# A change to a kernel

A Trainium2 kernel in raw Bass. Each change is traced through the code before it is run; then its result is given, and at the end why.

## The inputs

From the reference program:

~~~python
D_MODEL = 1024
BATCH = 1
SEQ = 512
DEPTH = 2
DEC_BATCH = 1
DEC_SEQ = 32
PAST_LEN = 256
CHUNK = 64
HEAD_DIM = 64
N_HEADS_A = 8
N_HEADS_B = 8
WIDTH_A = N_HEADS_A * HEAD_DIM
WIDTH_B = N_HEADS_B * HEAD_DIM
MIX_WIDTH = WIDTH_A + WIDTH_B
IDX_HEADS = 8
IDX_DIM = 64
TOPK_MAX = 256
Q_BLOCK = 128
N_BUCKETS = 32
T5_MAX_DISTANCE = 128
D_FF = 2816
CONV_WIDTH = 3
EPS = 1e-6
PROJ_SPLITS = (WIDTH_A, WIDTH_A, WIDTH_A, WIDTH_B, WIDTH_B, WIDTH_B, IDX_HEADS * IDX_DIM, IDX_DIM, IDX_HEADS)
PROJ_WIDTH = 3 * WIDTH_A + 3 * WIDTH_B + IDX_HEADS * IDX_DIM + IDX_DIM + IDX_HEADS
kernel_name = "hybrid_stickbreaking_dsa_convffn_step"
_drawn_inputs = setup_inputs
def setup_inputs(seed: int = 0) -> dict:
    key = jax.random.key(seed)
    ks = jax.random.split(key, 20)
    f32 = jnp.float32
    nrm = lambda k, shape, s=1.0: jax.random.normal(k, shape, f32) * s
    return {
        "x_prompt": nrm(ks[0], (BATCH, SEQ, D_MODEL)),
        "x_sample": nrm(ks[1], (DEC_BATCH, DEC_SEQ, D_MODEL)),
        "cache_a_k": nrm(ks[2], (DEPTH, DEC_BATCH, PAST_LEN, N_HEADS_A, HEAD_DIM)),
        "cache_a_v": nrm(ks[3], (DEPTH, DEC_BATCH, PAST_LEN, N_HEADS_A, HEAD_DIM)),
        "cache_b_k": nrm(ks[4], (DEPTH, DEC_BATCH, PAST_LEN, N_HEADS_B, HEAD_DIM)),
        "cache_b_v": nrm(ks[5], (DEPTH, DEC_BATCH, PAST_LEN, N_HEADS_B, HEAD_DIM)),
        "cache_idx_k": nrm(ks[6], (DEPTH, DEC_BATCH, PAST_LEN, IDX_DIM)),
        "state_ffn_conv": nrm(ks[7], (DEPTH, DEC_BATCH, CONV_WIDTH - 1, 2 * D_FF)),
        "rel_bias": nrm(ks[8], (N_BUCKETS, N_HEADS_B), 0.5),
        "norm1": 1.0 + nrm(ks[9], (DEPTH, D_MODEL), 0.01),
        "w_in": nrm(ks[10], (DEPTH, D_MODEL, PROJ_WIDTH), D_MODEL ** -0.5),
        "q_norm": 1.0 + nrm(ks[11], (DEPTH, HEAD_DIM), 0.01),
        "k_norm": 1.0 + nrm(ks[12], (DEPTH, HEAD_DIM), 0.01),
        "w_out": nrm(ks[13], (DEPTH, MIX_WIDTH, D_MODEL), MIX_WIDTH ** -0.5),
        "norm2": 1.0 + nrm(ks[14], (DEPTH, D_MODEL), 0.01),
        "w_up": nrm(ks[15], (DEPTH, D_MODEL, 2 * D_FF), D_MODEL ** -0.5),
        "conv_w": nrm(ks[16], (DEPTH, CONV_WIDTH, 2 * D_FF), CONV_WIDTH ** -0.5),
        "conv_b": nrm(ks[17], (DEPTH, 2 * D_FF), 0.01),
        "w_down": nrm(ks[18], (DEPTH, D_FF, D_MODEL), D_FF ** -0.5),
    }
def setup_inputs(seed=0):
    import zlib
    import numpy as np
    out = dict(_drawn_inputs(seed))
    spreads = {}
    factors = {'q_norm': 8.0, 'k_norm': 6.074, 'norm2': 3.924, 'conv_b': 4.445}
    for name, (base, spread) in spreads.items():
        noise = np.random.default_rng([zlib.crc32(name.encode()), seed]).standard_normal(out[name].shape)
        drawn = base * np.exp(spread * noise) if base else spread * noise
        out[name] = __import__('jax').numpy.asarray(drawn.astype(out[name].dtype))
    for name, factor in factors.items():
        out[name] = (out[name] * factor).astype(out[name].dtype)
    return out
~~~

## The kernel

This version passes the check below. Parts that the changes do not touch are left out, as marked.

~~~python
from contextlib import ExitStack
import math
import numpy as np
import concourse.bass as bass
from concourse import mybir
F32 = mybir.dt.float32
F32R = mybir.dt.float32r
BF16 = mybir.dt.bfloat16
ALU = mybir.AluOpType
ACT = mybir.ActivationFunctionType
P = 128
DM, SEQ, DEPTH, DEC, PAST = 1024, 512, 2, 32, 256
CHUNK, HD, NH, IDX_HEADS = 64, 64, 8, 8
DFF = 2816
EPS = 1e-6
N_BUCKETS, T5_MAX = 32, 128
TOK = SEQ + DEC
HALF = TOK // 2
KT = DM // P
PAIRS = NH // 2
QB = SEQ // P
KS = PAST + DEC
# ... lines 23 to 25 left out
FT = DFF // P
PARTS = [8, 8, FT - 16]
# ... lines 28 to 32 left out
LINE = 640
# ... lines 34 to 38 left out
def t5_bucket_of(rel):
    half, exact = N_BUCKETS // 2, N_BUCKETS // 4
# ... lines 41 to 58 left out
class Events:
    def __init__(self, sem, keys, by=1):
        self.sem = sem
        self.nth = {k: (i + 1) * by for i, k in enumerate(keys)}
        assert len(self.nth) == len(keys) and keys
        self.per_layer = len(keys) * by
    def at(self, layer, key, this_layer=True):
# ... lines 66 to 105 stand in the diff
    extra[n - 1] += [("G", "wo", 0, 0)]
    extra[n] += [("G", "wo", 1, 0)]
    s = []
    for i in range(n + 2):
        if i <= n:
            s += [("BL", i)]
        s += extra[i]
        if i >= 3 and B_TILES[i - 3][1] == QB - 1:
            s += [("BV", B_TILES[i - 3][0])]
        if i >= 2:
# ... lines 116 to 125 stand in the diff
    s += product("iq", 0) + [("E", "iq", 0), ("T", "ik", 0)]
    for p in range(1, PAIRS):
        s += product("iq", p) + [("IDX", p - 1), ("E", "iq", p)]
    pend = [("IDX", PAIRS - 1)]
# ... lines 130 to 155 stand in the diff
            s += product("ua", f + j)
            if f + j == 0:
                s += [("R", 2, KT - 2), ("R", 2, KT - 1), ("Y", "R", 2), ("M", "R", 2)]
            s += [("E", "ua", f + j)] + product("ug", f + j) + [("E", "ug", f + j), ("F", f + j)]
        for m in range(KT):
            s += product("wd", part * KT + m) + [("E", "wd", part * KT + m)]
# ... lines 162 to 167 stand in the diff
        if st[0] == "G" and st[3] == 1:
            assert units[n] == (st[1], st[2])
            if n + 2 < nu:
                out.append(("C", n + 2))
# ... lines 172 to 180 left out
def trunk(nc, io, out):
    units, steps = schedule()
# ... lines 183 to 190 left out
    with ctx:
        def sb(name, shape, dt=F32):
            return ctx.enter_context(nc.sbuf_tensor(name, shape, dt))
        def sem(name):
            return ctx.enter_context(nc.semaphore(name))
# ... lines 196 to 198 left out
        with ExitStack() as early:
            def eb(name, shape, dt=F32):
                return early.enter_context(nc.sbuf_tensor(name, shape, dt))
# ... lines 202 to 205 left out
        with ExitStack() as pro:
            x_nat = pro.enter_context(nc.sbuf_tensor("x_nat", [P, QB, DM], F32))
            xs_nat = pro.enter_context(nc.sbuf_tensor("xs_nat", [DEC, DM], F32))
# ... lines 209 to 215 left out
        q_pad = sb("q_pad", [P, 2, 2, TOK])
        k_t = sb("k_t", [P, 2, TOK])
        ik_t = sb("ik_t", [P, TOK])
        iks_t = sb("iks_t", [P, KS])
        q_smp = sb("q_smp", [P, PAIRS, 2, DEC])
# ... lines 221 to 232 left out
        rstd = sb("rstd", [P, TOK])
        va = sb("va", [P, TOK])
        vb = sb("vb", [P, TOK])
        sq = sb("sq", [P, 2, TOK])
        nraw = sb("nraw", [P, TOK])
# ... lines 238 to 253 left out
        a_ps = [ctx.enter_context(nc.psum_tensor(f"a_ps{i}", [P, 512], F32)) for i in range(4)]
# ... lines 255 to 257 left out
        def ev(name, keys, by=1):
            return Events(sem(name), keys, by)
# ... lines 260 to 262 left out
        g_full = ev("g_full", ends)
        g_free = [ev(f"g_free{i}", [u for n, u in enumerate(uses) if n % 2 == i]) for i in range(2)]
        par_in = ev("par_in", ["p"], 16 * 7)
        cache_in = {k: ev("cache_in_" + k, ["k"], 32 if k == "i" else 16) for k in "abi"}
        vcache_in = {k: ev("vcache_in_" + k, ["v"], 16) for k in "ab"}
        x_split = ev("x_split", [("X", i, j) for i in (1, 2) for j in range(KT)])
# ... lines 269 to 275 stand in the diff
        r_done = ev("r_done", norms)
        e_done = ev("e_done", [st for st in steps if st[0] == "E"])
        t_done = ev("t_done", [st for st in steps if st[0] == "T"])
        rows_out = ev("rows_out", [("ik",)] + [(n, p) for n in ("ak", "bk") for p in range(PAIRS)], 32)
# ... lines 280 to 299 left out
        o_full = ev("o_full", [("a", h) for h in heads] + [("a", "s")] + [("b", h) for h in heads] + [("b", "s")])
# ... lines 301 to 334 left out
        def halves(ap):
# ... lines 336 to 343 left out
        def unit_source(l, n):
            kind, i = units[n]
            if kind in ("wo",):
                src = io["w_out"][l][:, i * P:(i + 1) * P]
            elif kind == "ua":
                src = io["w_up"][l][:, i * P:(i + 1) * P]
            elif kind == "ug":
                src = io["w_up"][l][:, DFF + i * P:DFF + (i + 1) * P]
            elif kind == "wd":
                part, m = divmod(i, KT)
                r0 = sum(PARTS[:part]) * P
                src = io["w_down"][l][r0:r0 + PARTS[part] * P, m * P:(m + 1) * P]
            else:
                W = NH * HD
                at = {"aq": 0, "ak": W, "av": 2 * W, "bq": 3 * W, "bk": 4 * W, "bv": 5 * W, "iq": 6 * W, "ik": 7 * W}[kind]
                w = HD + IDX_HEADS if kind == "ik" else P
# ... lines 360 to 371 stand in the diff
        def w_view(t, c):
            off = [0, 512, 1024, 512 + COLS[1]][c]
# ... lines 374 to 378 left out
        def prob_f(j):
            return prob[:].rearrange("p a b -> p (a b)")[:, 0:TOK] if j % 2 == 0 else nraw[:]
        sq_keys = list(sq_done.nth)
# ... lines 382 to 389 stand in the diff
            eng.sem_inc(g_free[use_no[key] % 2].sem, 1)
        def g_free_now(eng, l, key):
# ... lines 392 to 408 left out
        def f_place(f):
            part = 0
# ... lines 411 to 414 left out
        def v_product(pe, l, w, h):
            p = h // 2
            if h == 0:
                pe.wait_ge(t_done.sem, t_done.at(l, ("T", w + "v", PAIRS - 1)))
# ... lines 419 to 424 left out
        def user_done(eng, l, kind, p, now=True):
# ... lines 426 to 442 left out
        def k_free(eng, l, kind, p):
            same, m = ring_before(k_use.index((kind, p)), len(k_use), 2)
            user_done(eng, l, *k_use[m], now=same)
# ... lines 446 to 463 left out
        def o_evac(dve, l, w, h):
            dve.wait_ge(o_full.sem, o_full.at(l, (w, h)))
            if (w, h) == ("a", 0):
                dve.wait_ge(g_full.sem, g_full.last(l, ("G", "wd", 3 * KT - 1)))
            t0 = 0 if w == "a" else PAIRS
            if h == "s":
                for e in range(2):
                    r = slice(e * HD, (e + 1) * HD)
                    src = a_ps[3][r, 0:PAIRS * 64].rearrange("p (t e q) -> p t e q", t=PAIRS, e=2)[:, :, e, :]
# ... lines 473 to 480 left out
        def _(sp):
# ... lines 482 to 494 left out
            for h in range(NH):
                src = bass.AP(t.tensor, h * LINE, [[1, P], [1, SEQ]])
                sp.dma_start(strip[:, h, :], src).then_inc(pro_line, 16)
                src = bass.AP(t.tensor, h * LINE + REL0 - PAST - (DEC - 1), [[1, DEC], [1, KS]])
                g, r = divmod(h, 4)
                sp.dma_start(bias_s[(3 - r) * DEC:(4 - r) * DEC, g, :], src).then_inc(pro_line, 16)
            with sp.Fori(0, DEPTH) as l:
                for st in steps:
# ... lines 503 to 511 left out
                        sp.wait_ge(g_full.sem, g_full.last(l, ("G", "wd", 3 * KT - 1)))
# ... lines 513 to 521 left out
                    elif k in ("kc", "kci"):
# ... lines 523 to 530 left out
                        if w == "i":
                            src = io["cache_idx_k"][l][0].rearrange("(t p) d -> p t d", p=P)
                            for e in range(2):
                                sp.dma_start(cache[:, :, e * HD:(e + 1) * HD], src).then_inc(cache_in["i"].sem, 16)
                        else:
                            src = io["cache_a_k" if w == "a" else "cache_b_k"][l][0].rearrange("(t p) h d -> p t (h d)", p=P)
# ... lines 537 to 539 left out
                            src = io["cache_a_v" if w == "a" else "cache_b_v"][l][0].rearrange("(t p) h d -> p t (h d)", p=P)
# ... lines 541 to 563 left out
                    elif k == "tail":
                        sp.wait_ge(tail_nat_done.sem, tail_nat_done.at(l, "t"))
                        sp.sem_inc(spacer, 1)
                        for j in range(4):
                            dst = out["p_conv" if j < 2 else "s_conv"][l][j % 2].rearrange("(f p) -> f p", p=P)
# ... lines 569 to 576 left out
        def _(act):
# ... lines 578 to 584 left out
            with act.Fori(0, DEPTH) as l:
                act.preload_act_table_set("natural_log_exp_and_others")
                for st in steps:
                    k = st[0]
                    if k == "C":
# ... lines 590 to 593 left out
                        act.wait_ge(g_full.sem, g_full.at(l, ("G", *units[m]), same))
                        act.activation(w_hi[:, n % SPLIT, 0:kt, 0:c], raw[:, n % RAW, 0:kt, 0:c], ACT.Copy).then_inc(hi_done.sem, 1)
                    elif k == "X":
# ... lines 597 to 599 left out
                        if which == 1:
                            act.wait_ge(x_new.sem, x_new.last(l, ("wd", 2 * KT + j)))
                        else:
                            act.wait_ge(x_new.sem, x_new.at(l, ("wo", j)))
                        if which == 1:
                            act.wait_ge(g_full.sem, g_full.last(l, ("G", "ug", FT - 1)))
                        else:
                            act.wait_ge(g_full.sem, g_full.at(l, ("G", "bk", PAIRS - 1)))
                        if j >= 2:
                            act.wait_ge(x_split.sem, x_split.at(l, ("X", which, j - 2)))
                        elif which == 2:
                            act.wait_ge(x_split.sem, x_split.at(l, ("X", 1, KT - 2 + j)))
                        else:
                            act.wait_ge(x_split.sem, x_split.last(l, ("X", 2, KT - 2 + j)))
                        act.activation(prob_f(j), x_t[:, j, :], ACT.Copy, scale=gains[:, which - 1, j:j + 1])
                        act.drain()
                        act.activation(h_hi[:, j, :], prob_f(j), ACT.Copy).then_inc(xg_done.sem, 1)
# ... lines 617 to 628 stand in the diff
                    elif k == "T":
                        kind, p = st[1], st[2]
                        act.wait_ge(g_full.sem, g_full.at(l, st))
                        g = gslot(st)
                        if kind in ("av", "bv"):
                            cols = slice(p * P, (p + 1) * P)
# ... lines 635 to 643 stand in the diff
                            ins = act.activation(vs_nat[kind[0]][0:DEC, 2, cols], g[0:DEC, 1, 0:P], ACT.Copy)
                            act.drain()
                            freed(act, st)
                            act.sem_inc(t_done.sem, 1)
                        else:
# ... lines 649 to 657 left out
                            act.drain()
                            freed(act, st)
                            act.sem_inc(t_done.sem, 1)
                    elif k == "IDX":
                        for e in range(2):
                            for b in range(1, IB):
# ... lines 664 to 668 left out
                                act.activation(prob[0:nq, i % 2, 0:w], a_ps[i % 4][0:nq, 0:w], ACT.Relu).then_inc(i_relu.sem, 1)
                    elif k == "AZ":
                        h = st[1]
                        for j, (o, w) in enumerate(ZB):
                            act.wait_ge(a_min.sem, a_min.at(l, (h, j)))
                            act.activation(work[:, o:o + w], work[:, o:o + w], ACT.Exp)
                            act.drain()
                            act.activation(work[:, o:o + w], work[:, o:o + w], ACT.Ln, bias=one_c[:, 0:1]).then_inc(a_ln.sem, 1)
                    elif k == "AW":
                        h = st[1]
                        act.wait_ge(as_full.sem, as_full.at(l, h))
                        act.wait_ge(o_full.sem, o_full.at(l, ("a", h - 1) if h else ("b", "s"), h > 0))
                        if h == 0:
                            act.wait_ge(a_prod.sem, a_prod.last(l, FT - 1))
# ... lines 683 to 694 stand in the diff
                        act.activation(wts[0:DEC, 512:768], a_ps[1][0:DEC, 0:256], ACT.Exp).then_inc(a_w.sem, 1)
                    elif k == "BX":
                        i = st[1]
# ... lines 698 to 702 left out
                    elif k == "BT":
                        t = btiles[st[1]]
                        act.wait_ge(bt_full.sem, bt_full.at(l, t))
                        if t[0] == "s":
                            act.activation(wts[:, t[1] * 384:t[1] * 384 + 256], a_ps[2][:, 0:256], ACT.Copy)
                            act.activation(wts[0:DEC, t[1] * 384 + 256:t[1] * 384 + 384], a_ps[2][0:DEC, 256:384], ACT.Copy).then_inc(bt_out.sem, 1)
                        else:
                            b = t[1]
                            n = min(b + 1, QB - 1)
                            dst = wts[:].rearrange("p (c q) -> p c q", q=P)[:, b:b + 3 * (n - 1) + 1:3, :]
# ... lines 713 to 716 left out
                    elif k == "O":
                        j = st[1]
                        act.wait_ge(o_out.sem, o_out.at(l, ("a" if j < PAIRS else "b", "s")))
# ... lines 720 to 734 left out
                    elif k == "F":
                        f = st[1]
                        act.wait_ge(c_done.sem, c_done.at(l, ("ug", f)))
                        act.activation(cbuf["ug"], cbuf["ug"], ACT.Silu).then_inc(silu.sem, 1)
                        act.wait_ge(a_prod.sem, a_prod.at(l, f))
                        part, j = f_place(f)
                        if j == 0:
                            if part:
                                act.wait_ge(g_full.sem, g_full.at(l, ("G", "wd", part * KT - 1)))
                            else:
                                act.wait_ge(g_full.sem, g_full.at(l, ("G", "wo", KT - 1)))
# ... lines 746 to 757 left out
        def _(pe):
# ... lines 759 to 778 left out
            with pe.Fori(0, DEPTH) as l:
                for st in steps:
# ... lines 781 to 786 left out
                    if k == "G":
# ... lines 788 to 796 left out
                                pe.wait_ge(x_split.sem, x_split.at(l, ("X", 1, j)))
                            if (kind, i) == ("ua", 0):
                                pe.wait_ge(x_split.sem, x_split.at(l, ("X", 2, j)))
# ... lines 800 to 814 left out
                        if st[3] == 1:
                            mm.then_inc(g_full.sem, 1)
                    elif k == "par":
# ... lines 818 to 820 left out
                        mm.then_inc(g_full.sem, 1)
                    elif k == "kc":
# ... lines 823 to 826 left out
                        mm.then_inc(g_full.sem, 1)
                    elif k == "kci":
# ... lines 829 to 831 left out
                        mm.then_inc(g_full.sem, 1)
                    elif k == "R":
                        _, which, j = st
                        if j == 0 and which == 1:
                            pe.wait_ge(v_done.sem, v_done.last(l, ("R", 2)))
                        if j == 0 and which == 2:
                            pe.wait_ge(b_exp.sem, b_exp.at(l, btiles[-1]))
                        pe.wait_ge(sq_done.sem, sq_done.at(l, st))
                        for a in range(2):
# ... lines 841 to 846 stand in the diff
                        mm.then_inc(g_full.sem, 1)
                    elif k == "T":
                        kind, p = st[1], st[2]
                        if kind == "bk":
                            pe.wait_ge(r_done.sem, r_done.at(l, ("bk", p)))
                            pe.sem_inc(spacer, 1)
                        else:
# ... lines 854 to 860 stand in the diff
                    elif k == "tail":
                        pe.wait_ge(e_done.sem, e_done.at(l, ("E", "ug", FT - 1)))
# ... lines 863 to 865 left out
                        mm.then_inc(g_full.sem, 1)
                    elif k == "IDX":
                        p = st[1]
                        pe.wait_ge(e_done.sem, e_done.at(l, ("E", "iq", p)))
                        if p == 0:
# ... lines 871 to 873 left out
                            pe.wait_ge(v_done.sem, v_done.at(l, ("R", 1)))
                        for e in range(2):
                            for b in range(1, IB):
# ... lines 877 to 882 left out
                                pe.matmul(a_ps[i % 4][0:nq, 0:w], q_pad[:, q_slot("iq", p), e, q0:q0 + nq], keys, start=True, stop=True).then_inc(i_full.sem, 1)
                    elif k == "AZ":
                        h = st[1]
                        p, e = divmod(h, 2)
                        pe.wait_ge(e_done.sem, e_done.at(l, ("E", "ak", p)))
# ... lines 888 to 904 left out
                        mm.then_inc(as_full.sem, 1)
                    elif k == "AW":
# ... lines 907 to 918 stand in the diff
                                    pe.matmul(zs[kb][:, p * 64:(p + 1) * 64], ks_t["a"][:, p, kb * P:kb * P + w], q_smp[:, p, :, :],
                                              start=(p == 0 and kb != 1), stop=False, skip_group_check=True)
# ... lines 921 to 926 stand in the diff
                            pe.matmul(zs[0], neg_ones, sps[1], start=False, stop=False, skip_group_check=True)
                            pe.matmul(zs[0], neg_ones[0:DEC, :], sps[2], start=False, stop=False, skip_group_check=True)
                            pe.matmul(zs[1], neg_tri, sps[1], start=False, stop=False, skip_group_check=True)
                            pe.matmul(zs[1], neg_ones[0:DEC, :], sps[2], start=False, stop=True, skip_group_check=True)
                            pe.matmul(zs[2], neg_tri[0:DEC, 0:DEC], sps[2], start=False, stop=True, skip_group_check=True).then_inc(as_full.sem, 1)
                            pe.wait_ge(a_w.sem, a_w.at(l, "s"))
                            pe.wait_ge(o_out.sem, o_out.at(l, ("a", NH - 1)))
# ... lines 934 to 938 left out
                            mm.then_inc(o_full.sem, 1)
# ... lines 940 to 961 left out
                                pe.wait_ge(r_done.sem, r_done.at(l, ("bk", p)))
# ... lines 963 to 1000 left out
        def _(dve):
# ... lines 1002 to 1022 left out
            with dve.Fori(0, DEPTH) as l:
                topk = topk_rounds(dve, l)
                for st in steps:
# ... lines 1026 to 1033 left out
                    elif k == "kc":
                        dve.wait_ge(g_full.sem, g_full.at(l, st))
                        dve.wait_ge(o_full.sem, o_full.last(l, (st[1], "s")))
# ... lines 1037 to 1039 left out
                        dve.drain()
                        dve.sem_inc(kc_done.sem, 1)
                        freed(dve, st)
                    elif k == "kci":
                        dve.wait_ge(g_full.sem, g_full.at(l, st))
                        dve.wait_ge(i_full.sem, i_full.last(l, itiles[-1]))
                        dve.tensor_copy(iks_t[:, 0:PAST], gslot(st)[:, 0, 0:PAST])
                        dve.drain()
                        dve.sem_inc(kc_done.sem, 1)
                        freed(dve, st)
                    elif k == "N" or k == "R" and st[2] == KT - 1:
                        if k == "N":
                            dve.wait_ge(g_full.sem, g_full.at(l, st))
                            dve.tensor_scalar(halves(va[:]), gview(st), 1.0 / HD, EPS, ALU.mult, ALU.add)
                        else:
                            dve.wait_ge(r_full.sem, r_full.at(l, st))
                            for a in range(2):
                                dve.tensor_scalar(va[:, a * HALF:(a + 1) * HALF], a_ps[a][:, 0:HALF], 1.0 / DM, EPS, ALU.mult, ALU.add)
                        dve.drain()
                        dve.sem_inc(v_done.sem, 1)
                        if k == "N":
# ... lines 1061 to 1076 stand in the diff
                                q_free(dve, l, "bq", p)
                                for e in range(2):
# ... lines 1079 to 1089 stand in the diff
                                dve.drain()
                                dve.tensor_copy(ks_t["b"][:, p, PAST:KS], k_t[:, k_slot("bk", p), SEQ:TOK])
                        dve.drain()
                        dve.sem_inc(r_done.sem, 1)
                    elif k == "E":
                        kind, p = st[1], st[2]
                        dve.wait_ge(g_full.sem, g_full.at(l, ("G", kind, p)))
                        g = gview(("G", kind, p))
                        if kind in ("iq", "aq"):
# ... lines 1099 to 1102 left out
                            if kind == "aq":
                                dve.drain()
                                if p == 0:
                                    dve.wait_ge(o_full.sem, o_full.last(l, ("b", "s")))
                                for e in range(2):
# ... lines 1108 to 1116 stand in the diff
                                dve.wait_ge(i_full.sem, i_full.last(l, itiles[-1]))
                                dve.wait_ge(kc_done.sem, kc_done.at(l, "i"))
                                dve.tensor_copy(ik_t[0:HD, :], dst[0:HD, :])
                                dve.tensor_copy(iks_t[0:HD, PAST:KS], dst[0:HD, SEQ:TOK])
# ... lines 1121 to 1126 stand in the diff
                            dve.tensor_tensor(halves(x_t[:, m, :]), halves(x_t[:, m, :]), g, ALU.add)
                        else:
                            col = p if kind == "ua" else FT + p
                            u = ubuf[kind]
                            if p == 0:
                                dve.wait_ge(r_done.sem, r_done.at(l, ("R", 2)))
# ... lines 1133 to 1140 left out
                            dve.drain()
                            dve.tensor_copy(tails[:, 0:2, col:col + 1].rearrange("p a b -> p (a b)"), u[:, SEQ:SEQ + 2])
                            dve.tensor_copy(tails[:, 2:4, col:col + 1].rearrange("p a b -> p (a b)"), u[:, U - 2:U])
                        dve.drain()
# ... lines 1145 to 1148 left out
                        if kind in ("ua", "ug"):
                            dve.wait_ge(c_tap.sem, c_tap.at(l, (kind, p)))
                            c = cbuf[kind]
                            for tap in (1, 0):
                                dve.scalar_tensor_tensor(c, u[:, tap:tap + U - 2], par[:, tap, col:col + 1], c, ALU.mult, ALU.add)
                                dve.drain()
                            dve.sem_inc(c_done.sem, 1)
                    elif k == "F":
                        f = st[1]
                        dve.wait_ge(silu.sem, silu.at(l, f))
                        dve.tensor_tensor(cbuf["ua"], cbuf["ua"], cbuf["ug"], ALU.mult)
                        dve.drain()
                        dve.sem_inc(a_prod.sem, 1)
                        part, j = f_place(f)
# ... lines 1163 to 1167 left out
                    elif k == "IDX":
                        for e in range(2):
                            for b in range(1, IB):
# ... lines 1171 to 1175 left out
                                if h == 0 and b == 1:
                                    dve.wait_ge(t_done.sem, t_done.at(l, ("T", "ik", 0)))
                                    dve.wait_ge(g_full.sem, g_full.last(l, ("G", "wd", 3 * KT - 1)))
                                dst = score_of(b)
# ... lines 1180 to 1183 left out
                                dve.drain()
# ... lines 1185 to 1189 left out
                    elif k == "AZ":
# ... lines 1191 to 1193 left out
                            dve.wait_ge(as_full.sem, as_full.at(l, h - 1))
                        else:
# ... lines 1196 to 1205 stand in the diff
                        for j, (r, o, w, z) in enumerate(views):
                            dve.tensor_scalar(work[0:r, o:o + w], z[0:r, 0:w], ZCAP, None, ALU.min).then_inc(a_min.sem, 1)
# ... lines 1208 to 1213 stand in the diff
                    elif k == "BL":
                        i = st[1]
                        if i < len(btiles):
# ... lines 1217 to 1227 left out
                            dve.drain()
                            dve.tensor_scalar(stat[:, i % 4, 1:2], stat[:, i % 4, 0:1], -1.0, None, ALU.mult).then_inc(b_max.sem, 1)
# ... lines 1230 to 1239 left out
            for i in range(QB + 1):
                r = P if i < QB else DEC
                dve.wait_ge(y_full, i + 1)
                dst = x_nat[:, i, :] if i < QB else xs_nat[:]
# ... lines 1244 to 1274 left out
def kernel(**inputs):
# ... lines 1276 to 1286 left out
    for name, a in data.items():
        arrays["in_" + name] = a
        io[name] = nc.dram_tensor("in_" + name, a.shape, mybir.dt.from_np(a.dtype), kind="ExternalInput").ap()
# ... lines 1290 to 1302 left out
~~~

## The check

Each version is built for the chip and then run in the instruction-level simulator with its race detector on. The run must end, and the outputs must be finite and agree with the reference within bounds. A version can fail by a data race, a semaphore race, a deadlock, NaN or inf, wrong values, a read of memory that it has not written, or a refusal by the build. The simulator fills memory that was never written with NaN and refuses most reads of bytes that still belong to an earlier tile.

## Change 1, to the kernel above

~~~diff
--- before.py
+++ after.py
@@ -66,40 +66,51 @@
         return layer * self.per_layer + (self.per_layer * this_layer + self.nth[key])
     def last(self, layer, key):
         return layer * self.per_layer + self.nth[key]
-def units_of_layer():
-    u = [("ik", 0)]
-    u += [("iq", p) for p in range(PAIRS)]
-    u += [("av", p) for p in range(PAIRS)]
-    for p in range(PAIRS):
-        u += [("aq", p), ("ak", p)]
-    u += [("bv", p) for p in range(PAIRS)]
-    for p in range(PAIRS):
-        u += [("bq", p), ("bk", p)]
-    u += [("wo", m) for m in range(KT)]
-    f = 0
-    for part, n in enumerate(PARTS):
-        for j in range(n):
-            u += [("ua", f + j), ("ug", f + j)]
-        u += [("wd", part * KT + m) for m in range(KT)]
-        f += n
-    return u
 def product(kind, i):
     return [("G", kind, i, 0), ("G", kind, i, 1)]
 B_TILES = [(h, b) for h in range(NH) for b in range(QB)] + [("s", 0), ("s", 1)]
+def a_phase():
+    fill = [("aq", 1), ("ak", 1), ("aq", 2), ("ak", 2), ("aq", 3), ("ak", 3), ("bv", 0), ("bv", 1), ("bv", 2)]
+    halves = [half for u in fill for half in product(*u)]
+    turn = [("T", "ak", 0)]
+    def take():
+        half = halves.pop(0)
+        if half[3] == 0:
+            return [half]
+        unit = half[1:3]
+        if unit[0] in ("ak", "bv"):
+            turn.append(("T", *unit))
+        return [half, ("E", *unit)]
+    def turned():
+        return [turn.pop(0)] if turn else []
+    s = []
+    for h in range(NH - 2):
+        s += [("AZ", h)] + take() + turned() + take() + [("AP", h), ("TOPK", 2), ("AS", h)]
+        s += take() + [("AW", h), ("TOPK", 2)] + turned()
+    assert not halves and not turn
+    bq, bk, bv = product("bq", 0), product("bk", 0), product("bv", 3)
+    s += [("AZ", 6), bq[0], bq[1], ("E", "bq", 0), ("S", "bq", 0), ("AP", 6), ("TOPK", 1), ("AS", 6)]
+    s += [("N", "bq", 0), ("Y", "bq", 0), bk[0], ("AW", 6), ("AZ", 7), ("M", "bq", 0), bk[1], ("E", "bk", 0), ("S", "bk", 0)]
+    s += [bv[0], ("AP", 7), ("TOPK", 1), ("AS", 7), ("N", "bk", 0), ("Y", "bk", 0), bv[1], ("AW", 7), ("M", "bk", 0)]
+    s += [("ASZ",), ("E", "bv", 3), ("T", "bv", 3), ("T", "bk", 0), ("TOPK", 2), ("ASS",), ("TOPK", 99)]
+    return s
 def b_phase():
     extra = {i: [] for i in range(len(B_TILES) + 2)}
+    late = {i: [] for i in range(len(B_TILES) + 2)}
     for p in range(1, PAIRS):
         i = 8 * (p - 1)
         halves = product("bq", p)
         extra[i] += [halves[0]]
-        extra[i + 1] += [halves[1], ("E", "bq", p)]
-        extra[i + 2] += [("N", "bq", p)]
+        extra[i + 1] += [halves[1], ("E", "bq", p), ("S", "bq", p)]
+        late[i + 2] += [("N", "bq", p)]
         halves = product("bk", p)
-        extra[i + 3] += [("Y", "bq", p), halves[0]]
-        extra[i + 4] += [("M", "bq", p), halves[1], ("E", "bk", p)]
-        extra[i + 5] += [("N", "bk", p)]
-        extra[i + 6] += [("Y", "bk", p), ("M", "bk", p)]
-        extra[i + 7] += [("T", "bk", p)]
+        extra[i + 3] += [halves[0], ("Y", "bq", p)]
+        late[i + 3] += [("M", "bq", p)]
+        extra[i + 4] += [halves[1], ("E", "bk", p), ("S", "bk", p)]
+        late[i + 5] += [("N", "bk", p)]
+        extra[i + 6] += [("Y", "bk", p)]
+        late[i + 6] += [("M", "bk", p)]
+        late[i + 7] += [("T", "bk", p)]
     n = len(B_TILES)
     for j in range(KT // 2):
         extra[25 + j] += [("O", j)]
@@ -116,10 +127,10 @@
             s += [("BT", i - 2)]
         if i < n:
             s += [("BX", i)]
+        s += late[i]
     s += [("BV", "s")]
     return s
 def schedule():
-    units = units_of_layer()
     s = [("par",), ("kc", "a"), ("kc", "b"), ("kci",)]
     s += [("X", 1, j) for j in range(KT)]
     s += product("ik", 0) + [("R", 1, j) for j in range(KT)] + [("Y", "R", 1), ("M", "R", 1), ("E", "ik", 0)]
@@ -130,26 +141,14 @@
     for p in range(PAIRS):
         s += product("av", p) + pend + [("E", "av", p)]
         pend = [("T", "av", p)]
-    s += [("TOPK", 6)]
-    for p in range(PAIRS):
-        s += product("aq", p) + pend + [("E", "aq", p)]
-        if p:
-            s += [("AS", 2 * p - 2), ("AW", 2 * p - 2), ("AZ", 2 * p - 1)]
-        s += [("TOPK", 4)] + product("ak", p) + [("E", "ak", p)]
-        if p:
-            s += [("AS", 2 * p - 1), ("AW", 2 * p - 1)]
-        s += [("TOPK", 4), ("AZ", 2 * p), ("T", "ak", p)]
-        pend = []
-    s += product("bv", 0) + [("E", "bv", 0), ("AS", 6), ("AW", 6), ("AZ", 7), ("TOPK", 6)] + product("bv", 1)
-    s += [("AS", 7), ("AW", 7), ("T", "bv", 0), ("E", "bv", 1), ("ASMP",), ("TOPK", 6), ("T", "bv", 1)]
-    s += product("bv", 2) + [("E", "bv", 2), ("TOPK", 6)] + product("bv", 3) + [("T", "bv", 2), ("E", "bv", 3), ("TOPK", 6)]
-    s += product("bq", 0) + [("T", "bv", 3), ("E", "bq", 0), ("N", "bq", 0), ("Y", "bq", 0), ("TOPK", 4), ("M", "bq", 0)]
-    s += product("bk", 0) + [("E", "bk", 0), ("N", "bk", 0), ("Y", "bk", 0), ("M", "bk", 0), ("TOPK", 99), ("T", "bk", 0)]
+    s += product("aq", 0) + pend + [("E", "aq", 0), ("TOPK", 3)] + product("ak", 0) + [("E", "ak", 0), ("TOPK", 1)]
+    s += a_phase()
     s += b_phase()
     s += [("O", j) for j in range(KT // 2, KT)]
     s += [("G", "wo", 0, 1), ("E", "wo", 0), ("X", 2, 0), ("G", "wo", 1, 1), ("E", "wo", 1), ("X", 2, 1)]
     for m in range(2, KT):
-        s += product("wo", m) + [("R", 2, m - 2), ("E", "wo", m), ("X", 2, m)]
+        halves = product("wo", m)
+        s += [halves[0], ("R", 2, m - 2), halves[1], ("E", "wo", m), ("X", 2, m)]
     f = 0
     for part, n in enumerate(PARTS):
         for j in range(n):
@@ -162,6 +161,7 @@
         f += n
     s += [("tail",)]
     out, n = [("L", 0), ("L", 1), ("C", 0), ("L", 2), ("C", 1), ("L", 3)], 0
+    units = [st[1:3] for st in s if st[0] == "G" and st[3] == 1]
     nu = len(units)
     for st in s:
         out.append(st)
@@ -269,7 +269,7 @@
         x_new = ev("x_new", [("wo", m) for m in range(KT)] + [("wd", m) for m in range(3 * KT)])
         xg_done = ev("xg_done", [("X", i, j) for i in (1, 2) for j in range(KT)])
         norms = [("R", 1)] + [(k, 0) for k in ("bq", "bk")] + [(k, p) for p in range(1, PAIRS) for k in ("bq", "bk")] + [("R", 2)]
-        sq_done = ev("sq_done", [st for st in steps if st[0] in ("R", "N")])
+        sq_done = ev("sq_done", [st for st in steps if st[0] in ("R", "S")])
         r_full = ev("r_full", [("R", 1, j) for j in range(KT)] + [("R", 2, j) for j in range(KT)])
         v_done = ev("v_done", norms)
         y_done = ev("y_done", norms)
@@ -360,12 +360,15 @@
                 src = io["w_in"][l][:, at + i * P:at + i * P + w]
             return src.rearrange("(k p) c -> p k c", p=P)
         q_use = [("iq", p) for p in range(PAIRS)] + [("aq", p) for p in range(PAIRS)] + [("bq", p) for p in range(PAIRS)]
-        k_use = [("ik", 0)] + [("av", p) for p in range(PAIRS)] + [("ak", p) for p in range(PAIRS)] \
-            + [("bv", p) for p in range(PAIRS)] + [("bk", p) for p in range(PAIRS)]
+        k_use = [("ik", 0)] + [("ak", p) for p in range(PAIRS)] + [("bk", p) for p in range(PAIRS)]
         def q_slot(kind, p):
             return q_use.index((kind, p)) % 2
         def k_slot(kind, p):
             return k_use.index((kind, p)) % 2
+        def rows_source(kind, p):
+            if kind in ("av", "bv"):
+                return (nraw, vb)[p % 2][:]
+            return k_t[:, k_slot(kind, p), :]
         def z_view(c):
             bank, off = [(0, 0), (1, 0), (2, 0), (1, COLS[1])][c]
             return a_ps[bank][:, off:off + COLS[c]]
@@ -382,8 +385,10 @@
         def before_sq(act, l, key):
             i = sq_keys.index(key)
             prev = sq_keys[i - 2]
-            e = r_full if prev[0] == "R" else g_full
-            act.wait_ge(e.sem, e.at(l, prev, i >= 2))
+            if prev[0] == "R":
+                act.wait_ge(r_full.sem, r_full.at(l, prev, i >= 2))
+            else:
+                act.wait_ge(g_full.sem, g_full.at(l, ("N", *prev[1:]), i >= 2))
         def sq_slot(key):
             return sq[:, sq_keys.index(key) % 2, :]
         def freed(eng, key):
@@ -617,12 +622,14 @@
                     elif k == "R":
                         before_sq(act, l, st)
                         act.activation(sq_slot(st), x_t[:, st[2], :], ACT.Square).then_inc(sq_done.sem, 1)
-                    elif k == "N":
+                    elif k == "S":
                         act.wait_ge(e_done.sem, e_done.at(l, ("E", st[1], st[2])))
                         before_sq(act, l, st)
                         act.activation(sq_slot(st), nraw[:], ACT.Square).then_inc(sq_done.sem, 1)
                     elif k == "Y":
                         act.wait_ge(v_done.sem, v_done.at(l, st[1:]))
+                        if st[1] == "bq" and st[2] < 2:
+                            act.wait_ge(g_full.sem, g_full.at(l, ("T", "bv", (1, 3)[st[2]])))
                         act.activation(vb[:], va[:], ACT.Ln)
                         act.drain()
                         act.activation(vb[:], vb[:], ACT.Exp, scale=-0.5).then_inc(y_done.sem, 1)
@@ -635,9 +642,9 @@
                             if p == 0 and kind == "av":
                                 act.wait_ge(g_full.sem, g_full.last(l, ("G", "wd", 3 * KT - 1)))
                                 act.wait_ge(v_out.sem, v_out.last(l, "b"))
-                            if p == 0 and kind == "bv":
+                            if kind == "bv":
+                                act.wait_ge(o_full.sem, o_full.at(l, ("a", 2 * p + 1)))
                                 act.wait_ge(v_out.sem, v_out.at(l, "a"))
-                                act.wait_ge(o_full.sem, o_full.at(l, ("a", NH - 1)))
                             act.activation(v_nat[:, :, cols], g[:, 0, :].rearrange("p (t c) -> p t c", t=QB), ACT.Copy)
                             if p == 0:
                                 act.wait_ge(o_full.sem, o_full.last(l, (kind[0], "s")))
@@ -683,12 +690,13 @@
                         for j, (o, w) in enumerate(ZB):
                             ins = act.activation(wts[:, o:o + w], a_ps[j][:, 0:w], ACT.Exp)
                         ins.then_inc(a_w.sem, 1)
-                    elif k == "ASMP":
+                    elif k == "ASZ":
                         for j, (r, o, w) in enumerate(((P, 0, 512), (DEC, 512, 256))):
                             act.wait_ge(a_min.sem, a_min.at(l, ("s", j)))
                             act.activation(work[0:r, o:o + w], work[0:r, o:o + w], ACT.Exp)
                             act.drain()
                             act.activation(work[0:r, o:o + w], work[0:r, o:o + w], ACT.Ln, bias=one_c[0:r, 0:1]).then_inc(a_ln.sem, 1)
+                    elif k == "ASS":
                         act.wait_ge(as_full.sem, as_full.at(l, "s"))
                         act.wait_ge(o_full.sem, o_full.at(l, ("a", NH - 1)))
                         act.activation(wts[:, 0:512], a_ps[0][:, 0:512], ACT.Exp)
@@ -841,6 +849,7 @@
                             mm = pe.matmul(a_ps[a][:, 0:HALF], ones, sq_slot(st)[:, a * HALF:(a + 1) * HALF], start=(j == 0), stop=(j == KT - 1))
                         mm.then_inc(r_full.sem, 1)
                     elif k == "N":
+                        st = ("S", *st[1:])
                         pe.wait_ge(sq_done.sem, sq_done.at(l, st))
                         for a in range(2):
                             mm = pe.matmul(g[:, a, 0:HALF], head_ones, sq_slot(st)[:, a * HALF:(a + 1) * HALF], start=True, stop=True)
@@ -854,7 +863,7 @@
                             pe.wait_ge(e_done.sem, e_done.at(l, ("E", kind, p)))
                             pe.sem_inc(spacer, 1)
                         c = HD + IDX_HEADS if kind == "ik" else P
-                        src = k_t[0:c, k_slot(kind, p), :]
+                        src = rows_source(kind, p)[0:c]
                         for t in range(QB):
                             pe.transpose(g[:, 0, t * P:t * P + c], src[:, t * P:(t + 1) * P], ident[0:c, 0:c])
                         pe.transpose(g[0:DEC, 1, 0:c], src[:, SEQ:TOK], ident[0:c, 0:c]).then_inc(g_full.sem, 1)
@@ -907,12 +916,12 @@
                         h = st[1]
                         pe.wait_ge(a_w.sem, a_w.at(l, h))
                         v_product(pe, l, "a", h)
-                    elif k == "ASMP":
-                        if True:
+                    elif k in ("ASZ", "ASS"):
+                        zs = [a_ps[0][:, 0:256], a_ps[0][:, 256:512], a_ps[1][0:DEC, 0:256]]
+                        if k == "ASZ":
                             pe.wait_ge(a_w.sem, a_w.at(l, NH - 1))
                             pe.wait_ge(kc_done.sem, kc_done.at(l, "a"))
                             pe.wait_ge(vcache_in["a"].sem, vcache_in["a"].at(l, "v"))
-                            zs = [a_ps[0][:, 0:256], a_ps[0][:, 256:512], a_ps[1][0:DEC, 0:256]]
                             for kb in range(SKB):
                                 for p in range(PAIRS):
                                     w = P if kb < 2 else DEC
@@ -921,6 +930,7 @@
                             for h in range(NH):
                                 mm = pe.matmul(zs[2][:, h * DEC:(h + 1) * DEC], ident_b[0:DEC, 0:DEC], causal_b[0:DEC, 0:DEC], start=False, stop=False, skip_group_check=True)
                             mm.then_inc(az_full.sem, 1)
+                        else:
                             pe.wait_ge(a_sp.sem, a_sp.at(l, ("s", 1)))
                             sps = [work[:, 0:256], work[:, 256:512], work[0:DEC, 512:768]]
                             pe.matmul(zs[0], neg_tri, sps[0], start=False, stop=False, skip_group_check=True)
@@ -1061,16 +1071,14 @@
                             freed(dve, st)
                     elif k == "M":
                         dve.wait_ge(y_done.sem, y_done.at(l, st[1:]))
-                        dve.tensor_tensor(va[:], va[:], vb[:], ALU.mult)
+                        dve.scalar_tensor_tensor(va[:], va[:], -0.5, vb[:], ALU.mult, ALU.mult)
                         dve.drain()
                         dve.tensor_tensor(va[:], va[:], vb[:], ALU.mult)
                         dve.drain()
-                        dve.tensor_scalar(va[:], va[:], -0.5, 1.5, ALU.mult, ALU.add)
-                        dve.drain()
                         if st[1] == "R":
-                            dve.tensor_tensor(rstd[:], va[:], vb[:], ALU.mult)
-                        else:
-                            dve.tensor_tensor(vb[:], va[:], vb[:], ALU.mult)
+                            dve.scalar_tensor_tensor(rstd[:], va[:], 1.5, vb[:], ALU.add, ALU.mult)
+                        else:
+                            dve.scalar_tensor_tensor(vb[:], va[:], 1.5, vb[:], ALU.add, ALU.mult)
                             dve.drain()
                             kind, p = st[1], st[2]
                             if kind == "bq":
@@ -1079,11 +1087,12 @@
                                     r = slice(e * HD, (e + 1) * HD)
                                     dve.scalar_tensor_tensor(q_pad[r, q_slot("bq", p), e, :], nraw[r, :], qk_gain[r, 0:1], vb[r, :], ALU.mult, ALU.mult)
                                 dve.drain()
-                                if p == 0:
+                                if p == 1:
                                     dve.wait_ge(o_full.sem, o_full.at(l, ("a", "s")))
-                                for e in range(2):
-                                    r = slice(e * HD, (e + 1) * HD)
-                                    dve.tensor_copy(q_smp[r, p, e, :], q_pad[r, q_slot("bq", p), e, SEQ:TOK])
+                                for pair in (range(2) if p == 1 else [p] if p else []):
+                                    for e in range(2):
+                                        r = slice(e * HD, (e + 1) * HD)
+                                        dve.tensor_copy(q_smp[r, pair, e, :], q_pad[r, q_slot("bq", pair), e, SEQ:TOK])
                             else:
                                 k_free(dve, l, "bk", p)
                                 dve.scalar_tensor_tensor(k_t[:, k_slot("bk", p), :], nraw[:], qk_gain[:, 1:2], vb[:], ALU.mult, ALU.mult)
@@ -1108,9 +1117,16 @@
                                     r = slice(e * HD, (e + 1) * HD)
                                     dve.tensor_copy(q_smp[r, p, e, :], q_pad[r, q_slot(kind, p), e, SEQ:TOK])
                         elif kind in ("ik", "av", "bv", "ak"):
-                            k_free(dve, l, kind, p)
+                            if kind in ("ik", "ak"):
+                                k_free(dve, l, kind, p)
+                            elif p >= 2:
+                                dve.wait_ge(g_full.sem, g_full.at(l, ("T", kind, p - 2)))
+                            elif kind == "av":
+                                dve.wait_ge(x_split.sem, x_split.at(l, ("X", 1, KT - 1)))
+                            else:
+                                dve.wait_ge(g_full.sem, g_full.at(l, ("T", "av", PAIRS - 2 + p)))
                             c = HD + IDX_HEADS if kind == "ik" else P
-                            dst = k_t[0:c, k_slot(kind, p), :]
+                            dst = rows_source(kind, p)[0:c]
                             dve.tensor_tensor(halves(dst), gview(("G", kind, p), c), halves(rstd[0:c, :]), ALU.mult)
                             dve.drain()
                             if kind == "ik":
@@ -1121,6 +1137,10 @@
                             if kind == "ak":
                                 dve.tensor_copy(ks_t["a"][:, p, PAST:KS], dst[:, SEQ:TOK])
                         elif kind in ("bq", "bk"):
+                            if (kind, p) == ("bq", 0):
+                                dve.wait_ge(g_full.sem, g_full.at(l, ("T", "bv", 2)))
+                            else:
+                                dve.wait_ge(sq_done.sem, sq_done.at(l, sq_keys[sq_keys.index(("S", kind, p)) - 1]))
                             dve.tensor_tensor(halves(nraw[:]), g, halves(rstd[:]), ALU.mult)
                         elif kind in ("wo", "wd"):
                             m = p % KT
@@ -1196,10 +1216,12 @@
                             dve.wait_ge(c_done.sem, c_done.last(l, ("ug", FT - 1)))
                         for j, (o, w) in enumerate(ZB):
                             dve.tensor_scalar(work[:, o:o + w], a_ps[j][:, 0:w], ZCAP, None, ALU.min).then_inc(a_min.sem, 1)
+                    elif k == "AP":
+                        h = st[1]
                         for j, (o, w) in enumerate(ZB):
                             dve.wait_ge(a_ln.sem, a_ln.at(l, (h, j)))
                             dve.tensor_tensor(work[:, o:o + w], work[:, o:o + w], a_ps[j][:, 0:w], ALU.max).then_inc(a_sp.sem, 1)
-                    elif k == "ASMP":
+                    elif k == "ASZ":
                         dve.wait_ge(az_full.sem, az_full.at(l, "s"))
                         dve.wait_ge(as_full.sem, as_full.at(l, NH - 1))
                         views = ((P, 0, 512, a_ps[0]), (DEC, 512, 256, a_ps[1]))
@@ -1208,6 +1230,7 @@
                         for j, (r, o, w, z) in enumerate(views):
                             dve.wait_ge(a_ln.sem, a_ln.at(l, ("s", j)))
                             dve.tensor_tensor(work[0:r, o:o + w], work[0:r, o:o + w], z[0:r, 0:w], ALU.max).then_inc(a_sp.sem, 1)
+                    elif k == "ASS":
                         o_evac(dve, l, "a", "s")
                     elif k == "AW":
                         o_evac(dve, l, "a", st[1])
~~~

### Trace

1. Hunks in order.
- `units_of_layer` goes. `a_phase` is new, and `b_phase` gains `late` lists and `S` steps.
- `schedule` uses `a_phase`, puts `R 2` between the halves of `wo`, and takes `units` from the G half-1 steps.
- `sq_done` is keyed by `S` instead of `N`.
- `k_use` shrinks from 17 to 9 entries. `rows_source` puts av/bv rows in `nraw`/`vb`.
- `before_sq` maps an `S` key to the `N` end in `g_full`. ACT gets `S`, a `T bv` wait in `Y`, and a per-pair `o_full` wait in `T bv`. `ASMP` becomes `ASZ` and `ASS`.
- PE `N` reads the `S` key; PE `T` uses `rows_source`.
- DVE: Newton step fused, `q_smp` copy deferred, new waits in `E`, and `AZ` split into `AZ` and `AP`.

2. `a_phase` by hand: `halves` has 9*2 = 18 entries and six heads take 3 each, so it ends empty.
- h0: AZ0, aq1.0, T ak0, aq1.1+E, AP0, AS0, ak1.0, AW0.
- h1: AZ1, ak1.1+E, T ak1, aq2.0, AP1, AS1, aq2.1+E, AW1.
- h2: AZ2, ak2.0, ak2.1+E, AP2, AS2, aq3.0, AW2, T ak2.
- h3: AZ3, aq3.1+E, ak3.0, AP3, AS3, ak3.1+E, AW3, T ak3.
- h4: AZ4, bv0.0, bv0.1+E, AP4, AS4, bv1.0, AW4, T bv0.
- h5: AZ5, bv1.1+E, T bv1, bv2.0, AP5, AS5, bv2.1+E, AW5, T bv2.

`turn` is empty, so the assert holds. AZ2 needs pair 1, AZ4 pair 2 and AZ6 pair 3; each E comes earlier.

3. Can a unit held open over two g slots deadlock PE? That needs two further uses between its halves. Only one occurs: T ak0 in aq1, T ak2 in aq3, T bv0 in bv1, N bk0 in bv3, wo1.0 in wo0. The tail runs bq0, N bq0, bk0, bv3.0, N bk0, bv3.1, T bv3, T bk0. N bk0 needs bk0's slot, freed by `E bk 0` ahead of it; T bv3 needs bv3's slot, freed by `E bv 3` ahead of it. In `b_phase` N, T and the halves of bq and bk do not overlap. No cycle.

4. Unit order: `units = [st[1:3] for st in s if st[0] == "G" and st[3] == 1]` is the order the assert walks, and `unit_source` indexes the returned list. The only overlapped units, wo0 and wo1, end in order 0, 1. `bk 3` is still the last product reading the first-norm activations, so X 2's wait on `("G", "bk", PAIRS - 1)` covers bv as well.

5. `nraw` as row store. Does E av0 overwrite `prob_f(7)`? It waits on `("X", 1, KT - 1)`, whose split consumes that buffer. E av2 waits T av0, E bv0 waits T av2 (PAIRS-2+0), E bv2 waits T bv0, E bq0 waits T bv2. E bk0 then waits on the preceding `sq_keys` entry, S bq0, so ACT's Square has read `nraw`; M bq0, the other reader, is earlier on DVE. E bq1 waits S bk0 and follows M bk0. ACT's X 2 write follows `x_new` of wo, which DVE raises after M bk3. Closed in both directions.

6. `vb` as row store. E av1 follows M R1 on DVE. E av3 waits T av1, E bv1 waits T av3, E bv3 waits T bv1 and stands after M bk0. The ACT writer `Y bq 0` waits T bv1; `Y bq 1` waits T bv3. Can Y bk0 hit live bv3 rows? No: E bv3 follows M bk0, which waits y_done of bk0. Y bk0 cannot start before N bk0's v_done, which DVE raises after M bq0. Y R2 needs a v_done later than M bk3.

7. The k ring. Indices: ik 0, ak 1..4, bk 5..8. ak2 reuses ak0's slot, after AZ1, AS1 and T ak0; ak3 reuses ak1's, after AZ3, AS3 and T ak1. bk0 (5) follows ak2 (3): T ak2 and AZ5 are earlier. bk1 (6) follows ak3 (4). Length 9 is odd as 17 was, so at the wrap ik still follows bk3 and index 1 still follows bk2. The bodies of `ring_before` and `user_done` are left out; each predecessor kind needed (ik, ak, bk) also occurred before, and every possible event on it stands earlier in the order.

8. `v_nat` shared by a and b. T bv0 overwrites pair 0 columns while heads 5 to 7 still run. It waits `("a", 2 * p + 1)`, i.e. heads 0 and 1 finished, plus `v_out` "a" for the DMA reader. T bv1 stands after AW4 and needs head 3; T bv2 needs head 5, and AW5 is ahead; T bv3 needs head 7, and AW7 is ahead. Closed without deadlock. `vs_nat` is per kind.

9. `q_smp`: M bq0 runs before ASZ reads the a queries, so its copy is held back. M bq1 waits `("a", "s")`, then copies pairs 0 and 1 from slots index 8%2 = 0 and 9%2 = 1. Slot 0 is next rewritten at M bq2, step late[11], so bq0's data is intact. p = 2, 3 copy themselves, and the reading tiles ("s") come last. All four pairs are written.

10. `sq`: keys are R1 0..7, S bq0, bk0, ... bk3 (8..15), then R2. S bq0 waits r_full of R1 6; S bq1 waits N bq0; R2 0 waits N bq3. There are 24 keys, so parity holds across layers. PE `N` waits on the `S` key after g is used under its own slot; the rebinding of `st` lasts only that trip.

11. The Newton step: (va*-0.5)*vb, times vb, then (va+1.5)*vb = vb*(1.5-0.5*va*vb²). Same formula, drains between dependent instructions kept; the Trainium skill's page on VectorE asks for such a wait, since same-engine program order does not make a read-after-write safe. SBUF operands start at partition 0.

12. `AZ`/`AP`: DVE takes minima, ACT does exp/ln, DVE takes the maximum later. `AS` on PE waits a_sp of AP, which precedes it on DVE. E steps between touch g, `q_pad`, `k_t`, `nraw`, not `work`. TOPK falls between AP and AS; formerly it also ran with `work` live (AZ, then TOPK, then AS) and with va/vb/nraw live (Y bq0, TOPK 4, M bq0), which exercised those buffers against it.

13. Tail order per engine.
- ACT: AZ6, S bq0, Y bq0, AW6, AZ7, S bk0, Y bk0, AW7, ASZ, T bv3, T bk0, ASS.
- DVE: E bq0, AP6, N bq0, AW6, AZ7, M bq0, E bk0, AP7, N bk0, AW7, M bk0, ASZ, E bv3, ASS.
- PE: N bq0, bk.0, AW6, AZ7, bk.1, bv.0, AS7, N bk0, bv.1, AW7, ASZ, T bv3, T bk0, ASS.

Every wait points back. PE's ASZ waits a_w of head 7 before overwriting banks 0 and 1; DVE's waits `as_full` of head 7 before writing `work`. The transposes between ASZ and ASS go to g, not to the open groups of banks 0 and 1, so their written-bits are untouched.

14. `b_phase` p=1: E+S at 1, N late 2, Y 3, M late 3, E bk 4, N late 5, Y and M 6, T late 7; tile 8 starts head 2, after M bk1. E bk1 follows M bq1. R 2 between the halves of wo: X 2 m-2 precedes it on ACT and R uses banks 0 and 1, not g.

15. No fault was found. The riskiest new access is `vb` holding bv1/bv3 rows against ACT's `Y`; `act.wait_ge(g_full.sem, g_full.at(l, ("T", "bv", (1, 3)[st[2]])))` closes it. What remains is the left-out ring, slot-use and TOPK code. The forecast is a pass.

Verdict before the run: it passes the check (chance of passing: 84 in 100).

### Result

The version passed the check.

## Why change 1 passed

A near version deadlocked:

~~~text
DeadlockException: Deadlock detected!
simulate(): machine quiescent with 9 timeline(s) still parked — deadlock:
  Core 0: ACT waits for PE, PE waits for ACT.
  The program has branches, so an instruction said to be still to come may never run.
  Core 0: ACT is stuck at I-1989 (Activation, kernel.py:661): o_full (Sem137) is 23 and must be >= 26. PE I-4793 (Matmult, kernel.py:441) adds 1 on each pass of its loop, and PE is stuck in that loop at I-5338; 17 more instructions would add to it.
[cut]
~~~

From that version to this one (the hunks that bear on the fault; 7 others are left out):

~~~diff
--- before.py
+++ after.py
@@ -656,7 +643,7 @@
                                 act.wait_ge(g_full.sem, g_full.last(l, ("G", "wd", 3 * KT - 1)))
                                 act.wait_ge(v_out.sem, v_out.last(l, "b"))
-                            if p == 0 and kind == "bv":
+                            if kind == "bv":
+                                act.wait_ge(o_full.sem, o_full.at(l, ("a", 2 * p + 1)))
                                 act.wait_ge(v_out.sem, v_out.at(l, "a"))
-                                act.wait_ge(o_full.sem, o_full.at(l, ("a", NH - 1)))
                             act.activation(v_nat[:, :, cols], g[:, 0, :].rearrange("p (t c) -> p t c", t=QB), ACT.Copy)
                             if p == 0:
~~~

The easiest place to break is `v_nat`, whose columns T `bv` refills while "a" heads still run. The schedule puts `("T", "bv", 0)` after `("AW", 4)`. The line that keeps this right is `act.wait_ge(o_full.sem, o_full.at(l, ("a", 2 * p + 1)))`. It holds each pair only for its own two heads: 1, 3, 5 and 7, whose AW steps all stand earlier.

The near version's schedule is not printed, but the count in the message fits T bv0 at the same point; it kept `o_full.at(l, ("a", NH - 1))` for `p == 0`. `o_full` has 8 + 1 + 8 + 1 = 18 keys. `at` in the first layer therefore asks for 18 + 8 = 26 for head 7, the number in the message. The count 23 is 18 + 5: heads 0 to 4 done, exactly the state after AW4. Heads 5 to 7 need ACT for `AZ` and `AW`, which stand behind T bv0 on ACT's in-order stream, so ACT and PE wait on each other. Which PE wait I-5338 is, the message does not name; it is likely one on ACT's work for T bv0 or head 5.

In the kernel before the change the same wait was safe because T bv0 followed `("AW", 7)`. The rule is from the code: an engine may not wait for work that needs its own later steps.

On a chip. No chip run of this version is shown, and a pass in the simulator leaves that open.

The trace in hindsight. Step 8 decided it: it matched each pair's wait to an AW already issued, the place where the near version stuck.

Step 12 is false in "E steps between touch g, `q_pad`, `k_t`, `nraw`, not `work`". Between `AZ` and `AP`, E bv1 in head 5 also writes `vb`, E aq writes `q_smp`, and E ak writes `ks_t`. `work` does stay untouched.

Step 7 rested on the left-out bodies of `ring_before` and `user_done`. Step 3 rested on the left-out lines that build `uses`, and step 12 on the left-out TOPK code. The pass settles these doubts for the simulator only. Step 15 named `vb` as riskiest; the near run shows that `v_nat` broke.

To carry over. When a transpose or copy moves earlier among heads that still run, compare each wait on its engine's in-order stream with what that engine must still do for the awaited count; a wait for the last head cannot stay where that head needs the engine's own later steps, and here it became one for the heads that use those columns.
